# HGRN2 output path: gain and gate product moved ahead of the RMS reciprocal in the Vector engine's per-head schedule

A Trainium2 kernel in raw Bass, reviewed for correctness before it was run.

## The reference

~~~python
import jax, jax.numpy as jnp
from jax import lax
import numpy as np
D_MODEL = 4096
BATCH = 1
SEQ = 256
DEPTH = 1
CHUNK = 64
WINDOW = 128
WIN_CHUNKS = WINDOW // CHUNK
ATTN_HEAD_DIM = 128
ATTN_Q_HEADS = D_MODEL // 256
ATTN_KV_HEADS = ATTN_Q_HEADS // 4
ATTN_WIDTH = ATTN_Q_HEADS * ATTN_HEAD_DIM
KV_WIDTH = ATTN_KV_HEADS * ATTN_HEAD_DIM
HGRN_HEADS = D_MODEL // 256
HGRN_EXPAND = 128
HGRN_HEAD_V = 128
HGRN_WIDTH = HGRN_HEADS * HGRN_EXPAND
HGRN_V_WIDTH = HGRN_HEADS * HGRN_HEAD_V
SPLITS = (ATTN_WIDTH, KV_WIDTH, KV_WIDTH, ATTN_WIDTH,
          HGRN_WIDTH, HGRN_WIDTH, HGRN_V_WIDTH, HGRN_V_WIDTH,
          D_MODEL, D_MODEL)
N_IN = int(sum(SPLITS))
SPLIT_POINTS = tuple(int(p) for p in np.cumsum(SPLITS)[:-1])
EPS = 1e-6
kernel_name = "hybrid_swa_sink_hgrn2_gated_merge"
def rmsnorm(x, gain):
    xf = x.astype(jnp.float32)
    y = xf * lax.rsqrt(jnp.mean(xf * xf, axis=-1, keepdims=True) + EPS)
    return (y * gain.astype(jnp.float32)).astype(x.dtype)
def _band(t, n_chunks):
    parts = [jnp.pad(t, ((0, 0), (j, 0), (0, 0), (0, 0), (0, 0)))[:, :n_chunks]
             for j in range(WIN_CHUNKS - 1, -1, -1)]
    return jnp.concatenate(parts, axis=2)
def window_sink_attention(q, k, v, sinks):
    B, S, _ = q.shape
    n_chunks = S // CHUNK
    grp = ATTN_Q_HEADS // ATTN_KV_HEADS
    qc = q.reshape(B, n_chunks, CHUNK, ATTN_KV_HEADS, grp, ATTN_HEAD_DIM)
    kb = _band(k.reshape(B, n_chunks, CHUNK, ATTN_KV_HEADS, ATTN_HEAD_DIM), n_chunks)
    vb = _band(v.reshape(B, n_chunks, CHUNK, ATTN_KV_HEADS, ATTN_HEAD_DIM), n_chunks)
    scale = ATTN_HEAD_DIM ** -0.5
    scores = jnp.einsum('bnckgd,bnmkd->bnkgcm', qc, kb).astype(jnp.float32) * scale
    shift = jnp.repeat(jnp.arange(WIN_CHUNKS - 1, -1, -1), CHUNK)
    valid = (jnp.arange(n_chunks)[:, None] - shift[None, :]) >= 0
    scores = jnp.where(valid[None, :, None, None, None, :], scores, -jnp.inf)
    sink = sinks.astype(jnp.float32).reshape(1, 1, ATTN_KV_HEADS, grp, 1, 1)
    m = jnp.maximum(jnp.max(scores, axis=-1, keepdims=True), sink)
    p = jnp.exp(scores - m)
    p = p / (jnp.sum(p, axis=-1, keepdims=True) + jnp.exp(sink - m))
    o = jnp.einsum('bnkgcm,bnmkd->bnckgd', p.astype(v.dtype), vb)
    return o.reshape(B, S, ATTN_WIDTH)
def hgrn2_chunkwise(q, f, i, lb):
    B, S, _ = q.shape
    n_chunks = S // CHUNK
    qf = jax.nn.silu(q.astype(jnp.float32))
    fg = lb + (1.0 - lb) * jax.nn.sigmoid(f.astype(jnp.float32))
    kf = 1.0 - fg
    gf = jnp.log(fg)
    vf = i.astype(jnp.float32)
    def to_chunks(t, d):
        return t.reshape(B, n_chunks, CHUNK, HGRN_HEADS, d).transpose(1, 0, 3, 2, 4)
    causal = jnp.tril(jnp.ones((CHUNK, CHUNK), dtype=bool))
    def step(state, xs):
        qc, kc, gc, vc = xs
        G = jnp.cumsum(gc, axis=2)
        diff = G[:, :, :, None, :] - G[:, :, None, :, :]
        decay = jnp.exp(jnp.where(causal[:, :, None], diff, -jnp.inf))
        attn = jnp.einsum('bhtk,bhsk,bhtsk->bhts', qc, kc, decay)
        o = (jnp.einsum('bhts,bhsv->bhtv', attn, vc)
             + jnp.einsum('bhtk,bhkv->bhtv', qc * jnp.exp(G), state))
        G_last = G[:, :, -1:, :]
        state = (jnp.exp(G_last[:, :, 0, :])[..., None] * state
                 + jnp.einsum('bhsk,bhsv->bhkv', kc * jnp.exp(G_last - G), vc))
        return state, o
    s0 = jnp.zeros((B, HGRN_HEADS, HGRN_EXPAND, HGRN_HEAD_V), jnp.float32)
    _, o = lax.scan(step, s0, (to_chunks(qf, HGRN_EXPAND), to_chunks(kf, HGRN_EXPAND),
                               to_chunks(gf, HGRN_EXPAND), to_chunks(vf, HGRN_HEAD_V)))
    return o.transpose(1, 0, 3, 2, 4).reshape(B, S, HGRN_HEADS, HGRN_HEAD_V)
def setup_inputs(seed: int = 0) -> dict:
    key = jax.random.key(seed)
    ks = jax.random.split(key, 10)
    f32 = jnp.float32
    x = jax.random.normal(ks[0], (BATCH, SEQ, D_MODEL), f32)
    norm_gain = 1.0 + 0.02 * jax.random.normal(ks[1], (DEPTH, D_MODEL), f32)
    w_in = jax.random.normal(ks[2], (DEPTH, D_MODEL, N_IN), f32) * D_MODEL ** -0.5
    attn_sinks = 0.5 * jax.random.normal(ks[3], (DEPTH, ATTN_Q_HEADS), f32)
    lb_logits = jax.random.normal(ks[4], (DEPTH + 1, HGRN_WIDTH), f32)
    hgrn_norm_gain = 1.0 + 0.02 * jax.random.normal(ks[5], (DEPTH, HGRN_V_WIDTH), f32)
    w_up_attn = jax.random.normal(ks[6], (DEPTH, ATTN_WIDTH, D_MODEL), f32) * ATTN_WIDTH ** -0.5
    w_up_hgrn = jax.random.normal(ks[7], (DEPTH, HGRN_V_WIDTH, D_MODEL), f32) * HGRN_V_WIDTH ** -0.5
    w_out = jax.random.normal(ks[8], (DEPTH, D_MODEL, D_MODEL), f32) * D_MODEL ** -0.5
    final_norm_gain = 1.0 + 0.02 * jax.random.normal(ks[9], (D_MODEL,), f32)
    return {"x": x, "norm_gain": norm_gain, "w_in": w_in, "attn_sinks": attn_sinks,
            "lb_logits": lb_logits, "hgrn_norm_gain": hgrn_norm_gain,
            "w_up_attn": w_up_attn, "w_up_hgrn": w_up_hgrn, "w_out": w_out,
            "final_norm_gain": final_norm_gain}
def reference(x, norm_gain, w_in, attn_sinks, lb_logits, hgrn_norm_gain,
              w_up_attn, w_up_hgrn, w_out, final_norm_gain):
    B, S, _ = x.shape
    lower_bounds = jnp.cumsum(jax.nn.softmax(lb_logits.astype(jnp.float32), axis=0), axis=0)
    for l in range(DEPTH):
        h = rmsnorm(x, norm_gain[l])
        proj = jnp.einsum('bsd,dn->bsn', h, w_in[l])
        qa, ka, va, za, qb, fb, ib, zb, ga, gb = jnp.split(proj, SPLIT_POINTS, axis=-1)
        a = window_sink_attention(qa, ka, va, attn_sinks[l]) * jax.nn.silu(za)
        ob = hgrn2_chunkwise(qb, fb, ib, lower_bounds[l])
        ob = ob * lax.rsqrt(jnp.mean(ob * ob, axis=-1, keepdims=True) + EPS)
        ob = ob.reshape(B, S, HGRN_V_WIDTH) * hgrn_norm_gain[l].astype(jnp.float32)
        b = ob.astype(x.dtype) * jax.nn.silu(zb)
        y = (jax.nn.sigmoid(ga) * jnp.einsum('bsc,cd->bsd', a, w_up_attn[l])
             + jax.nn.sigmoid(gb) * jnp.einsum('bsc,cd->bsd', b, w_up_hgrn[l]))
        x = x + jnp.einsum('bsd,de->bse', y, w_out[l])
    return rmsnorm(x, final_norm_gain)
_drawn_inputs = setup_inputs
def setup_inputs(seed=0):
    import zlib
    import numpy as np
    out = dict(_drawn_inputs(seed))
    spreads = {}
    factors = {'norm_gain': 5.871, 'attn_sinks': 8.0, 'hgrn_norm_gain': 8.0, 'final_norm_gain': 2.81}
    for name, (base, spread) in spreads.items():
        noise = np.random.default_rng([zlib.crc32(name.encode()), seed]).standard_normal(out[name].shape)
        drawn = base * np.exp(spread * noise) if base else spread * noise
        out[name] = __import__('jax').numpy.asarray(drawn.astype(out[name].dtype))
    for name, factor in factors.items():
        out[name] = (out[name] * factor).astype(out[name].dtype)
    return out
~~~

## The kernel before

This version passed the check below.

Parts that the change does not touch are left out, as marked.

~~~python
from contextlib import ExitStack
import concourse.bass as bass
from concourse import mybir
P = 128
F32 = mybir.dt.float32
F32R = mybir.dt.float32r
ALU = mybir.AluOpType
ACT = mybir.ActivationFunctionType
AX_X = mybir.AxisListType.X
SEQ = 256
TT = SEQ // P
D = 4096
KT = D // P
HD = 128
HEADS = 16
KVH = 4
GH = 4
GROUPS = HEADS // GH
CHUNK = 64
CHUNKS = SEQ // CHUNK
BLK = GH * HD
WID = HEADS * HD
UT = WID // P
NB = D // BLK
EPS = 1e-6
SCALE = float(HD) ** -0.5
C_QA, C_KA, C_VA, C_ZA = 0, WID, WID + KVH * HD, WID + 2 * KVH * HD
C_QB = C_ZA + WID
C_FB, C_IB, C_ZB = C_QB + WID, C_QB + 2 * WID, C_QB + 3 * WID
C_GA = C_ZB + WID
C_GB = C_GA + D
HALVES = [CHUNK // 2 >> i for i in range(6)]
NL = len(HALVES)
L_G, L_END = NL, NL + 1
T_LEV = 0
T_AM = T_LEV + (NL + 1) * P
T_SCAN = T_AM + P + SEQ
T_ID = T_SCAN + SEQ
T_MEAN = T_ID + P
T_ALL = T_MEAN + P
RING = 4
N_HG = GROUPS * 4 * KT
N_KV = N_HG + 2 * KT
N_AT = N_KV + GROUPS * 2 * KT
N_GATE = 2 * KT + 2 * UT
N_MERGE = N_AT + NB * N_GATE
Y_AT = [0, 2] + [GH * (j - 1) for j in range(2, NB)]
# ... lines 48 to 54 left out
def build(nc, x, norm_gain, w_in, attn_sinks, lb_logits, hgrn_norm_gain, w_up_attn, w_up_hgrn,
          w_out, final_norm_gain, tables, out):
    ctx = ExitStack()
    with ctx:
        def sb(name, shape, dt=F32):
            return ctx.enter_context(nc.sbuf_tensor(name, shape, dt))
        def sem(name):
            return ctx.enter_context(nc.semaphore(name))
# ... lines 63 to 73 left out
        tab = sb("tab", [P, T_ALL])
        vec = sb("vec", [P, 80])
        lb = sb("lb", [P, HEADS])
        oml = sb("oml", [P, HEADS])
# ... lines 78 to 100 left out
        osq, q = at(q, "osq", [P, SEQ])
        rs, q = at(q, "rs", [P, SEQ])
        bb1, q = at(q, "bb1", [P, SEQ])
        bb2, q = at(q, "bb2", [P, SEQ])
        assert q <= b2
        x_in, q = at(region_base, "x_in", [P, TT, D])
# ... lines 107 to 127 left out
        acc = ctx.enter_context(nc.psum_tensor("acc", [P, 2, 2 * BLK], F32))
        lev = ctx.enter_context(nc.psum_tensor("lev", [P, 2 * 512], F32))
        mis = ctx.enter_context(nc.psum_tensor("mis", [P, 512], F32))
        outp = ctx.enter_context(nc.psum_tensor("outp", [P, 512], F32))
# ... lines 132 to 143 left out
        sig_f_done = sem("sig_f_done")
        silu_done, i_copied, kv_copied, qa_copied = sem("silu_done"), sem("i_copied"), sem("kv_copied"), sem("qa_copied")
        fg_done, kf_done, ln_done, g_done = sem("fg_done"), sem("kf_done"), sem("ln_done"), sem("g_done")
        dec_args, dec_done, dec_mul, iv_done = sem("dec_args"), sem("dec_done"), sem("dec_mul"), sem("iv_done")
        kd_tr, kd_copied, levels_done = sem("kd_tr"), sem("kd_copied"), sem("levels_done")
        masked, att_done, kv_done = sem("masked"), sem("att_done"), sem("kv_done")
        st_done = [sem(f"st_done{i}") for i in range(CHUNKS - 1)]
        ho_done, osq_done, mean_done, root_done, rs_done = sem("ho_done"), sem("osq_done"), sem("mean_done"), sem("root_done"), sem("rs_done")
        bb1_done, bb2_done, b_hi_done, b_lo_done = sem("bb1_done"), sem("bb2_done"), sem("b_hi_done"), sem("b_lo_done")
        qvw_done, score_done, s_masked, mx_done, negm_done = sem("qvw_done"), sem("score_done"), sem("s_masked"), sem("mx_done"), sem("negm_done")
        p_exp, den_done, rden_done, p_norm = sem("p_exp"), sem("den_done"), sem("rden_done"), sem("p_norm")
# ... lines 155 to 173 left out
        def diag_scores(t):
            return lev[:, t * 512 + NL * CHUNK:t * 512 + NL * CHUNK + P]
        spots = [lev[:, 0:512], lev[:, 512:1024], mis[:, :], outp[:, :]]
        kv_spot = [mis[:, 0:HD], outp[:, SEQ:SEQ + HD], mis[:, HD:2 * HD]]
        def heads(slot):
            return proj[:, bass.ds(slot, 1), :].rearrange("p one (h t) -> p (one h) t", h=GH)
        def flat(slot):
            return proj[:, bass.ds(slot, 1), :].rearrange("p one n -> p (one n)")
        def rows(slot):
            return proj[:, bass.ds(slot, 1), :].rearrange("p one (t n) -> p (one t) n", t=TT)
        block = ctx.enter_context(nc.Block())
        @block.sync
        def _(sp):
# ... lines 187 to 196 left out
            def load_steps(n, w, col, steps, first=0):
                with sp.Fori(0, steps // (2 * RING)) as c:
                    for r in range(RING):
                        sp.wait_ge(lo_ready, c * (2 * RING) + n(2 * r - 2 * RING + 2))
                        sp.dma_start(raw[:, r, :, :], w[:, bass.ds(c * (2 * RING) + (first + 2 * r), 2), bass.ds(col, BLK)]
                                     ).then_inc(w_landed[r], 16)
            def load_first(w, col):
                for r in range(RING):
                    sp.dma_start(raw[:, r, :, :], w[:, 2 * r:2 * r + 2, bass.ds(col, BLK)]).then_inc(w_landed[r], 16)
                sp.dma_start(tab[:, 0:T_ID], tables[:, 0:T_ID]).then_inc(tab_in, 16)
                with sp.Fori(1, KT // (2 * RING)) as c:
                    for r in range(RING):
                        sp.wait_ge(lo_ready, c * (2 * RING) + (2 * r - 2 * RING + 2))
                        sp.dma_start(raw[:, r, :, :], w[:, bass.ds(c * (2 * RING) + 2 * r, 2), bass.ds(col, BLK)]
                                     ).then_inc(w_landed[r], 16)
            load_first(w_in_r, C_FB)
# ... lines 213 to 228 left out
            def load_tail(n, par):
                cols = bass.ds(n * BLK, BLK)
                sp.dma_start(xr[:, :, cols], x_rows[:, :, cols]).then_inc(xr_in[par], 16)
                sp.dma_start(fgain[:, cols], fgain_rows[:, cols]).then_inc(xr_in[par], 16)
# ... lines 233 to 250 left out
        def _(pe):
# ... lines 252 to 276 left out
            def levels(t):
# ... lines 278 to 281 left out
                return tok
            def hgrn_side(k, hd, slot, b):
                if k == 14:
                    pe.wait_ge(dec_mul, hd(1))
# ... lines 286 to 288 left out
                if k == 14 or k == 18:
                    t = (k - 14) // 4
                    tok = levels(t)
                    nc.tensor.matmul(diag_scores(t), kf[:, tok], heads(slot + 1)[:, b, tok],
                                     start=True, stop=True).then_inc(levels_done, 1)
                if k == 18:
# ... lines 295 to 301 left out
                if k == 22:
                    pe.wait_ge(att_done, hd(0) * 2 + 2)
                    pe.wait_ge(st_done[-1], hd(1))
                    for t in range(TT):
                        nc.tensor.matmul(outp[:, t * P:(t + 1) * P], iv[:, t, :], at_m[:, t, :], start=True, stop=False)
                        for c in range(max(1, 2 * t), 2 * t + 2):
                            cols = slice(c * CHUNK, (c + 1) * CHUNK)
                            m = nc.tensor.matmul(outp[:, cols], state[:, c - 1, :], qg[:, cols],
                                                 start=False, stop=c == 2 * t + 1)
                    m.then_inc(ho_done, 1)
                if k == 24:
                    pe.wait_ge(osq_done, hd(1))
                    nc.tensor.matmul(outp[:, SEQ:2 * SEQ], tab[:, T_MEAN:T_MEAN + P], osq[:, :],
                                     start=True, stop=True).then_inc(mean_done, 1)
            def attn_side(k, hd, g):
                if k == 1:
                    pe.wait_ge(qvw_done, hd(1))
                    keys = k_att[:, bass.ds(g, 1), :].rearrange("p one t -> p (one t)")
                    nc.tensor.matmul(lev[:, 0:P], qw[:, 0:P], keys[:, 0:P], start=True, stop=True)
                    nc.tensor.matmul(lev[:, P:P + SEQ], qw[:, P:SEQ], keys, start=True, stop=True).then_inc(score_done, 1)
# ... lines 322 to 326 left out
                if k == 11:
                    pe.wait_ge(pt_copied, hd(1))
                    nc.tensor.matmul(outp[:, 0:P], vw[:, 0, :], p_t[:, 0, :], start=True, stop=True)
                    nc.tensor.matmul(outp[:, P:SEQ], vw[:, 0, :], p_t[:, 1, :], start=True, stop=False)
                    nc.tensor.matmul(outp[:, P:SEQ], vw[:, 1, :], p_t[:, 2, :], start=False, stop=True).then_inc(pv_done, 1)
            pe.wait_ge(vec_in, 48)
            pe.wait_ge(ident_in, 16)
            nc.tensor.transpose(outp[:, 0:80], vrow[0:80, :], ident[0:80, 0:80]).then_inc(vec_tr, 1)
            def input_pair(p):
                pe.wait_ge(x_scaled, p + 1)
# ... lines 337 to 347 left out
                m.then_inc(x_tr, 1)
            def hgrn_group(n, g, hd, slot, side):
                before = [(i_copied, g), (silu_done, g * 2), (sig_f_done, g + 1), (silu_done, g * 2 + 1)]
                for b in range(4):
                    free = before[b] if side or b >= 2 else None
                    for k in range(KT):
# ... lines 354 to 360 left out
                        if side:
                            hgrn_side(k, lambda i, b=b: hd(b + i), slot, b)
                        elif b == 0 and k % 2 == 0 and k // 2 + 3 < KT // 2:
                            input_pair(k // 2 + 3)
# ... lines 365 to 370 left out
            n = count(N_HG)
            before = [(i_copied, GROUPS), (silu_done, 2 * GROUPS), (kv_copied, 1), (kv_copied, 2)]
            for b in range(4):
                for k in range(KT):
# ... lines 375 to 381 left out
            def attn_blocks(n, hd, g):
                before = [(qa_copied, g + 1), (silu_done, g + (2 * GROUPS + 1))]
                for b in range(2):
                    for k in range(KT):
# ... lines 386 to 390 left out
            def merge(n, j, side):
                before = [(qa_copied, GROUPS), (silu_done, 3 * GROUPS)] if side else [(ya_done, j), (yb_part, j)]
                for k in range(2 * KT):
                    step_t(n, k, k // KT, h_hi, h_lo, k % KT, k % KT == KT - 1, before[k // KT])
# ... lines 395 to 416 left out
        def _(act):
# ... lines 418 to 423 left out
            def silu(dst, par, n_end):
                act.wait_ge(pe_done, n_end)
                nc.scalar.activation(dst, acc[:, par, :], ACT.Silu).then_inc(silu_done, 1)
            def hgrn_epilogue(b, par, n_end, slot):
                if b == 2:
                    act.wait_ge(pe_done, n_end)
                    nc.scalar.activation(flat(slot + 2), acc[:, par, :], ACT.Copy).then_inc(i_copied, 1)
                elif b == 0:
                    act.wait_ge(pe_done, n_end)
                    nc.scalar.activation(flat(slot), acc[:, par, :], ACT.Sigmoid).then_inc(sig_f_done, 1)
                else:
                    silu(flat(slot + b), par, n_end)
            def hgrn_side(k, hd, g1, slot, b):
                if k == 11:
                    if b == 0:
                        act.wait_ge(i_copied, g1)
                    nc.scalar.activation(iv[:, :, :], rows(slot + 2)[:, :, b * HD:(b + 1) * HD], ACT.Copy).then_inc(iv_done, 1)
                if k == 2:
                    act.wait_ge(fg_done, hd(1))
# ... lines 443 to 451 left out
                if k == 24:
                    act.wait_ge(ho_done, hd(1))
                    nc.scalar.activation(osq[:, :], outp[:, 0:SEQ], ACT.Square).then_inc(osq_done, 1)
                if k == 26:
                    act.wait_ge(mean_done, hd(1))
                    nc.scalar.activation(rs[:, :], outp[:, SEQ:2 * SEQ], ACT.Sqrt, bias=eps_t[:, :]).then_inc(root_done, 1)
                if k == 31:
                    act.wait_ge(bb2_done, hd(1))
                    nc.scalar.activation(b_hi[:, bass.ds(hd(0), 1), :].rearrange("p one t -> p (one t)"), bb2[:, :], ACT.Copy
                                         ).then_inc(b_hi_done, 1)
            def attn_side(k, hd, g):
                if k == 5:
                    act.wait_ge(negm_done, hd(1))
                    cuts = (slice(0, P), slice(P, P + SEQ))
                    for t in range(TT):
                        nc.scalar.activation(s_sb[:, cuts[t]], s_sb[:, cuts[t]], ACT.Exp, bias=negm[:, t:t + 1],
                                             accum_out=rowsum[:, t:t + 1])
                    nc.scalar.activation(esink[:, 0:TT], negm[:, 0:TT], ACT.Exp, bias=sink[:, bass.ds(hd(0), 1)]).then_inc(p_exp, 1)
                if k == 10:
                    act.wait_ge(p_tr, hd(1))
                    nc.scalar.activation(p_t[:, :, :], mis[:, 0:3 * P].rearrange("p (i t) -> p i t", i=3), ACT.Copy).then_inc(pt_copied, 1)
                if k == 14:
                    act.wait_ge(aa_done, hd(1))
                    nc.scalar.activation(a_hi[:, bass.ds(hd(0), 1), :].rearrange("p one t -> p (one t)"), aa[:, :], ACT.Copy
                                         ).then_inc(a_hi_done, 1)
            def attn_load(k, hd, g, qslot, b):
                if k == 0:
                    act.wait_ge(qa_copied, g + 1)
                    act.wait_ge(kv_copied, 2)
                    nc.scalar.activation(qw[:, :], heads(qslot)[:, b, :], ACT.Copy, scale=SCALE)
                    nc.scalar.activation(vw[:, :, :], v_att[:, :, bass.ds(g * HD, HD)], ACT.Copy).then_inc(qvw_done, 1)
            act.wait_ge(sink_in, 16)
            act.wait_ge(eps_set, 1)
# ... lines 485 to 500 left out
            def input_pair(p):
                act.wait_ge(x_tr, p + 1)
                for i in range(2):
                    kt = 2 * p + i
                    m = nc.scalar.activation(h_hi[:, kt, :], spots[p % 4][:, i * SEQ:(i + 1) * SEQ], ACT.Copy, scale=vec[:, kt:kt + 1])
                m.then_inc(h_hi_done, 1)
            round_step(count(0), 0, fresh=True)
            round_step(count(0), 1, fresh=True)
            input_pair(0)
            def hgrn_group(n, hd, g, slot, prev_slot, side, first=False):
                for b in range(4):
                    for k in range(KT):
# ... lines 513 to 523 left out
                        if k == 12 and not (first and b == 0):
                            pb = (b - 1) % 4
                            hgrn_epilogue(pb, pb % 2, n(b * KT), slot if b else prev_slot)
                        if side:
                            hgrn_side(k, lambda i, b=b: hd(b + i), g, prev_slot, b)
# ... lines 529 to 569 left out
                        if k == 7:
                            silu(flat(((GROUPS - 1) % 2) * 2 + 1), 1, n(0))
                        attn_side(k % 16, lambda i: h0 + i, GROUPS - 1)
                    if k == KT + 8:
                        act.wait_ge(pe_done, n(KT))
                        nc.scalar.activation(flat(j), acc[:, 0, :], ACT.Sigmoid).then_inc(sig_a_done, 1)
                    if k == 2 * KT + 3:
                        act.wait_ge(pe_done, n(2 * KT))
                        nc.scalar.activation(sig_b[:, :, :], acc[:, 1, :].rearrange("p (h t) -> p h t", h=GH), ACT.Sigmoid).then_inc(sig_b_done, 1)
            merge(count(N_AT), 0, True)
            with act.Fori(1, NB) as j:
                merge(count(N_AT, N_GATE, j), j, False)
            def project(n, first, a):
                for b in range(2):
                    for k in range(KT):
                        if first and b == 0 and k in Y_AT:
                            j = Y_AT.index(k)
                            act.wait_ge(y_done, j + 1)
                            nc.scalar.activation(h_hi[:, j * GH:(j + 1) * GH, :], heads(j), ACT.Copy).then_inc(y_hi_done, 1)
                        round_step(n, b * KT + k)
                        if k == 6 and not (first and b == 0):
                            squares(a(b - 1))
            def squares(i):
                for t in range(TT):
                    act.wait_ge(res_done, i * 2 + (t + 1))
                    m = nc.scalar.activation(sq_o[:, :], xr[:, t, bass.ds(i * BLK, BLK)], ACT.Square,
                                             accum_out=ssq[:, t, bass.ds(i, 1)])
                    m.then_inc(rsq_done, 1)
                    act.wait_ge(rsq_done, i * 2 + (t + 1))
            project(count(N_MERGE), True, count(0))
            with act.Fori(1, NB // 2) as m:
                project(count(N_MERGE, 2 * KT, m), False, count(0, 2, m))
            nc.scalar.activation(small[:, 6:7], eps_t[:, :], ACT.Sqrt)
            squares(NB - 1)
            act.wait_ge(fs_sum, 1)
            nc.scalar.activation(small[:, 2:4], small[:, 0:2], ACT.Sqrt, scale=1.0 / D, bias=eps_t[:, :]).then_inc(fs_root, 1)
            act.wait_ge(fs_rs, 1)
            act.wait_ge(gained, NB)
            for i in range(4):
                cols = slice(i * (D // 4), (i + 1) * (D // 4))
                nc.scalar.activation(xr[:, 1, cols], xr[:, 1, cols], ACT.Copy, scale=small[:, 5:6]).then_inc(fin_s, 1)
        @block.vector
        def _(dve):
            def rest_step(n, k):
                dve.wait_ge(hi_ready, n(k + 1))
                nc.vector.tensor_tensor(w_lo[:, k % RING, :], raw[:, (k // 2) % RING, k % 2, :],
                                        w_hi[:, k % RING, :].bitcast(F32), ALU.subtract).then_inc(lo_ready, 1)
            def hgrn_side(k, hd, f_count, z_count, slot, b):
                if k == 0:
                    dve.wait_ge(sig_f_done, f_count)
                    dve.wait_ge(lb_ready, 2)
                    f = heads(slot)[:, b, :]
                    nc.vector.tensor_scalar(fg[:, :], f, oml[:, bass.ds(hd(0), 1)], lb[:, bass.ds(hd(0), 1)], ALU.mult, ALU.add).then_inc(fg_done, 1)
                    dve.wait_ge(fg_done, hd(1))
                    nc.vector.tensor_scalar(kf[:, :], fg[:, :], -1.0, 1.0, ALU.mult, ALU.add).then_inc(kf_done, 1)
                if k == 3:
                    dve.wait_ge(ln_done, hd(1))
                    nc.vector.tensor_tensor_scan(g_view, tab[:, T_SCAN:T_SCAN + SEQ], gl[:, :], 0.0, ALU.mult, ALU.add).then_inc(g_done, 1)
                if k in (4, 5, 6):
                    if k == 4:
                        dve.wait_ge(g_done, hd(1))
                    for i in (2 * (k - 4), 2 * (k - 4) + 1):
                        m = HALVES[i]
                        gv = g_view.rearrange("p (c two m) -> p c two m", two=2, m=m)
                        dv = decay[:, i, :].rearrange("p (c two m) -> p c two m", two=2, m=m)
                        mid = gv[:, :, 0, m - 1:m].broadcast_to([P, SEQ // (2 * m), m])
                        nc.vector.tensor_tensor(dv[:, :, 0, :], mid, gv[:, :, 0, :], ALU.subtract)
                        nc.vector.tensor_tensor(dv[:, :, 1, :], gv[:, :, 1, :], mid, ALU.subtract)
                    if k == 6:
                        gv = g_view.rearrange("p (c t) -> p c t", t=CHUNK)
                        end = gv[:, :, CHUNK - 1:CHUNK].broadcast_to([P, CHUNKS, CHUNK])
                        nc.vector.tensor_tensor(decay[:, L_END, :].rearrange("p (c t) -> p c t", t=CHUNK), end, gv,
                                                ALU.subtract).then_inc(dec_args, 1)
                if k in (10, 11, 12, 13):
                    qh = heads(slot + 1)[:, b, :]
                    if k in (10, 12):
                        dve.wait_ge(dec_done, hd(0) * 2 + (k - 8) // 2)
                    if k == 10:
                        dve.wait_ge(kf_done, hd(1))
                        dve.wait_ge(silu_done, z_count - 1)
                    for i in (() if k == 13 else (2 * (k - 10), 2 * (k - 10) + 1)):
                        m = HALVES[i]
                        dv = decay[:, i, :].rearrange("p (c two m) -> p c two m", two=2, m=m)
                        kv = kf[:, :].rearrange("p (c two m) -> p c two m", two=2, m=m)
                        qv = qh.rearrange("p (c two m) -> p c two m", two=2, m=m)
                        nc.vector.tensor_tensor(dv[:, :, 0, :], dv[:, :, 0, :], kv[:, :, 0, :], ALU.mult)
                        nc.vector.tensor_tensor(dv[:, :, 1, :], dv[:, :, 1, :], qv[:, :, 1, :], ALU.mult)
                    if k == 13:
                        nc.vector.tensor_tensor(qg[:, :], g_view, qh, ALU.mult)
                        nc.vector.tensor_tensor(decay[:, L_END, :], decay[:, L_END, :], kf[:, :], ALU.mult).then_inc(dec_mul, 1)
                if k in (16, 20):
                    t = (k - 16) // 4
                    dve.wait_ge(levels_done, hd(0) * 2 + (t + 1))
                    for i in range(NL):
                        own = late_half(tab[:, T_LEV + i * P:T_LEV + (i + 1) * P], i)
                        nc.vector.tensor_tensor(late_half(lev_m[:, i, :], i), level_scores(t, i), own, ALU.mult)
                    nc.vector.tensor_tensor(lev_m[:, NL, :], diag_scores(t), tab[:, T_LEV + NL * P:T_LEV + (NL + 1) * P],
                                            ALU.mult).then_inc(masked, 1)
                if k in (17, 21):
                    t = (k - 17) // 4
                    dve.wait_ge(masked, hd(0) * 2 + (t + 1))
                    nc.vector.tensor_reduce(at_m[:, t, :], lev_m[:, :, :].rearrange("p l t -> p t l"), AX_X, ALU.add).then_inc(att_done, 1)
                if k == 21:
                    dve.wait_ge(kv_done, hd(1))
                    nc.vector.tensor_copy(state[:, 0, :], kv_spot[0]).then_inc(st_done[0], 1)
                    for c in range(1, CHUNKS - 1):
                        dve.wait_ge(st_done[c - 1], hd(1))
                        end = g_view[:, c * CHUNK + CHUNK - 1:c * CHUNK + CHUNK]
                        nc.vector.scalar_tensor_tensor(state[:, c, :], state[:, c - 1, :], end, kv_spot[c],
                                                       ALU.mult, ALU.add).then_inc(st_done[c], 1)
                if k in (27, 28):
                    dve.wait_ge(root_done, hd(1))
                    tok = slice((k - 27) * P, (k - 26) * P)
                    nc.vector.reciprocal(rs[:, tok], rs[:, tok]).then_inc(rs_done, 1)
                if k == 29:
                    dve.wait_ge(rs_done, hd(0) * 2 + 2)
                    nc.vector.scalar_tensor_tensor(bb1[:, :], outp[:, 0:SEQ], vec[:, bass.ds(hd(64), 1)], rs[:, :],
                                                   ALU.mult, ALU.mult).then_inc(bb1_done, 1)
                if k == 30:
                    dve.wait_ge(bb1_done, hd(1))
                    dve.wait_ge(silu_done, z_count)
                    nc.vector.tensor_tensor(bb2[:, :], bb1[:, :], heads(slot + 3)[:, b, :], ALU.mult).then_inc(bb2_done, 1)
                if k == 31:
                    dve.wait_ge(b_hi_done, hd(1))
                    hi = b_hi[:, bass.ds(hd(0), 1), :].rearrange("p one t -> p (one t)").bitcast(F32)
                    nc.vector.tensor_tensor(b_lo[:, bass.ds(hd(0), 1), :].rearrange("p one t -> p (one t)"), bb2[:, :], hi,
                                            ALU.subtract).then_inc(b_lo_done, 1)
            def attn_side(k, hd, z_count, zslot, b):
                cuts = (slice(0, P), slice(P, P + SEQ))
                if k == 3:
                    dve.wait_ge(score_done, hd(1))
                    nc.vector.tensor_tensor(s_sb[:, :], lev[:, 0:P + SEQ], tab[:, T_AM:T_AM + P + SEQ], ALU.add).then_inc(s_masked, 1)
                if k == 4:
                    dve.wait_ge(s_masked, hd(1))
                    nc.vector.reduce_max(mx[:, 0:1], s_sb[:, cuts[0]], AX_X)
                    nc.vector.reduce_max(mx[:, 1:2], s_sb[:, cuts[1]], AX_X).then_inc(mx_done, 1)
                    dve.wait_ge(mx_done, hd(1))
                    nc.vector.tensor_scalar(negm[:, 0:TT], mx[:, 0:TT], sink[:, bass.ds(hd(0), 1)], -1.0, ALU.max, ALU.mult
                                            ).then_inc(negm_done, 1)
                if k == 6:
                    dve.wait_ge(p_exp, hd(1))
                    nc.vector.tensor_tensor(den[:, 0:TT], rowsum[:, 0:TT], esink[:, 0:TT], ALU.add).then_inc(den_done, 1)
                    dve.wait_ge(den_done, hd(1))
                    nc.vector.reciprocal(rden[:, 0:TT], den[:, 0:TT]).then_inc(rden_done, 1)
                if k == 7:
                    dve.wait_ge(rden_done, hd(1))
                    nc.vector.tensor_scalar(s_sb[:, cuts[0]], s_sb[:, cuts[0]], rden[:, 0:1], None, ALU.mult)
                    nc.vector.tensor_scalar(s_sb[:, cuts[1]], s_sb[:, cuts[1]], rden[:, 1:2], None, ALU.mult).then_inc(p_norm, 1)
                if k == 13:
                    dve.wait_ge(pv_done, hd(1))
                    dve.wait_ge(silu_done, z_count)
                    nc.vector.tensor_tensor(aa[:, :], outp[:, 0:SEQ], heads(zslot)[:, b, :], ALU.mult).then_inc(aa_done, 1)
                if k == 15:
                    dve.wait_ge(a_hi_done, hd(1))
                    hi = a_hi[:, bass.ds(hd(0), 1), :].rearrange("p one t -> p (one t)").bitcast(F32)
                    nc.vector.tensor_tensor(a_lo[:, bass.ds(hd(0), 1), :].rearrange("p one t -> p (one t)"), aa[:, :], hi,
                                            ALU.subtract).then_inc(a_lo_done, 1)
            nc.vector.memset(eps_t[:, :], EPS).then_inc(eps_set, 1)
            dve.wait_ge(vec_tr, 1)
            nc.vector.tensor_copy(vec[:, :], outp[:, 0:80]).then_inc(vec_ready, 1)
            for t in range(TT):
                dve.wait_ge(x_landed[2 * t + 1], 16)
                last = x_in[:, t, 3 * (D // 4):D]
                if t:
                    dve.wait_ge(xsq_v, 1)
                nc.vector.scalar_tensor_tensor(sq_v[:, :], last, 1.0, last, ALU.mult, ALU.mult,
                                               accum_out=small[:, 12 + 3 * t:13 + 3 * t]).then_inc(xsq_v, 1)
            dve.wait_ge(xsq, 4)
            dve.wait_ge(xsq_v, 2)
            nc.vector.tensor_reduce(small[:, 4:6], small[:, 10:16].rearrange("p (t part) -> p t part", part=3), AX_X, ALU.add
                                    ).then_inc(xs_sum, 1)
            dve.wait_ge(xs_root, 1)
            nc.vector.reciprocal(small[:, 8:10], small[:, 6:8]).then_inc(xs_rs, 1)
            dve.wait_ge(xs_rs, 1)
            def scale_pair(p):
                cols = slice(2 * p * P, 2 * (p + 1) * P)
                for t in range(1 if p < 3 else TT):
                    m = nc.vector.tensor_scalar(x_in[:, t, cols], x_in[:, t, cols], small[:, 8 + t:9 + t], None, ALU.mult)
                m.then_inc(x_scaled, 1)
            def input_pair(p):
                dve.wait_ge(h_hi_done, p + 1)
                for i in range(2):
                    kt = 2 * p + i
                    m = nc.vector.scalar_tensor_tensor(h_lo[:, kt, :], spots[p % 4][:, i * SEQ:(i + 1) * SEQ], vec[:, kt:kt + 1],
                                                       h_hi[:, kt, :].bitcast(F32), ALU.mult, ALU.subtract)
                m.then_inc(h_lo_done, 1)
            for p in range(3):
                scale_pair(p)
            rest_step(count(0), 0)
            rest_step(count(0), 1)
            dve.wait_ge(vec_ready, 1)
            input_pair(0)
            def lower_bound(k):
                if k == 1:
                    dve.wait_ge(sink_in, 16)
                    dve.wait_ge(tab_in, 16)
                    l0, l1 = vec[:, 32:48], vec[:, 48:64]
                    nc.vector.tensor_tensor(lbw[:, 32:48], l0, l1, ALU.max).then_inc(lb_chain, 1)
                    dve.wait_ge(lb_chain, 1)
                    nc.vector.tensor_tensor(lbw[:, 0:16], l0, lbw[:, 32:48], ALU.subtract)
                    nc.vector.tensor_tensor(lbw[:, 16:32], l1, lbw[:, 32:48], ALU.subtract).then_inc(lb_chain, 1)
                if k == 8:
                    dve.wait_ge(lb_exp, 1)
                    nc.vector.tensor_tensor(lbw[:, 48:64], lbw[:, 0:16], lbw[:, 16:32], ALU.add).then_inc(lb_chain, 1)
                    dve.wait_ge(lb_chain, 3)
                    nc.vector.reciprocal(lbw[:, 64:80], lbw[:, 48:64]).then_inc(lb_chain, 1)
                    dve.wait_ge(lb_chain, 4)
                    nc.vector.tensor_tensor(lb[:, :], lbw[:, 0:16], lbw[:, 64:80], ALU.mult).then_inc(lb_ready, 1)
                    dve.wait_ge(lb_ready, 1)
                    nc.vector.tensor_scalar(oml[:, :], lb[:, :], -1.0, 1.0, ALU.mult, ALU.add).then_inc(lb_ready, 1)
            def hgrn_group(n, hd, g, prev_slot, side):
                for b in range(4):
                    for k in range(KT):
                        if not side and b == 0 and k % 2 == 0 and k // 2 + 1 < KT // 2:
                            if k // 2 + 3 < KT // 2:
                                scale_pair(k // 2 + 3)
                            input_pair(k // 2 + 1)
                        if not side and b == 0:
                            if k + 2 < KT:
                                rest_step(n, k + 2)
                        else:
                            rest_step(n, b * KT + k)
                        if not side and b == 1:
                            lower_bound(k)
                        if not side and b == 1 and k == 0:
                            dve.wait_ge(h_lo_done, KT // 2)
                            nc.vector.memset(lev_m[:, :, :], 0.0)
                        if side:
                            hgrn_side(k, lambda i, b=b: hd(b + i), g, g * 2, prev_slot, b)
            hgrn_group(count(0), None, 0, 4, False)
            with dve.Fori(1, GROUPS) as g:
                hgrn_group(count(0, 4 * KT, g), count(-GH, GH, g), g, ((g + 1) % 2) * 4, True)
# ... lines 802 to 815 left out
            def merge(n, j, side):
                for k in range(N_GATE):
# ... lines 818 to 823 left out
                    if k == 2 * KT + UT + 3:
                        dve.wait_ge(pe_done, n(2 * KT + UT))
                        dve.wait_ge(sig_a_done, j + 1)
                        nc.vector.tensor_tensor(flat(j), flat(j), acc[:, 0, :], ALU.mult).then_inc(ya_done, 1)
            def add_b(j, n_end):
                dve.wait_ge(pe_done, n_end)
                dve.wait_ge(sig_b_done, j + 1)
                sb_flat = sig_b[:, :, :].rearrange("p h t -> p (h t)")
                nc.vector.tensor_tensor(sb_flat, sb_flat, acc[:, 1, :], ALU.mult).then_inc(yb_part, 1)
                dve.wait_ge(yb_part, j + 1)
                dve.wait_ge(ya_done, j + 1)
# ... lines 835 to 838 left out
            def residual(i, par, n_end):
                dve.wait_ge(pe_done, n_end)
                cols = bass.ds(i * BLK, BLK)
                for t in range(TT):
                    nc.vector.tensor_tensor(xr[:, t, cols], xr[:, t, cols], acc[:, par, t * BLK:(t + 1) * BLK], ALU.add
                                            ).then_inc(res_done, 1)
            def apply_gain(i):
                dve.wait_ge(rsq_done, i * 2 + 2)
                cols = bass.ds(i * BLK, BLK)
                gv = fgain[:, cols].unsqueeze(1).broadcast_to([P, TT, BLK])
                nc.vector.tensor_tensor(xr[:, :, cols], xr[:, :, cols], gv, ALU.mult).then_inc(gained, 1)
            def project(n, first, a):
                for b in range(2):
                    for k in range(KT):
                        if first and b == 0 and k in Y_AT:
                            j = Y_AT.index(k)
                            dve.wait_ge(y_hi_done, j + 1)
                            nc.vector.tensor_tensor(h_lo[:, j * GH:(j + 1) * GH, :], heads(j),
                                                    h_hi[:, j * GH:(j + 1) * GH, :].bitcast(F32), ALU.subtract).then_inc(y_lo_done, 1)
                        rest_step(n, b * KT + k)
# ... lines 859 to 878 left out
            for i in range(4):
                cols = slice(i * (D // 4), (i + 1) * (D // 4))
                nc.vector.tensor_scalar(xr[:, 0, cols], xr[:, 0, cols], small[:, 4:5], None, ALU.mult).then_inc(fin_v, 1)
_INS = ["x", "norm_gain", "w_in", "attn_sinks", "lb_logits", "hgrn_norm_gain", "w_up_attn", "w_up_hgrn",
        "w_out", "final_norm_gain"]
# ... lines 884 to 901 left out
def kernel(**inputs):
# ... lines 903 to 908 left out
    for name in _INS:
        a = _np.ascontiguousarray(inputs[name])
        arrays[f"in_{name}_dram"] = a
        args.append(nc.dram_tensor(f"in_{name}_dram", a.shape, _mybir.dt.from_np(a.dtype), kind="ExternalInput").ap())
    arrays["tables_dram"] = constant_tables(_np)
    args.append(nc.dram_tensor("tables_dram", (P, T_ALL), _mybir.dt.float32, kind="ExternalInput").ap())
    args.append(nc.dram_tensor("out_0_dram", (1, SEQ, D), _mybir.dt.float32, kind="ExternalOutput").ap())
# ... lines 916 to 919 left out
~~~

## The change

The change shortens the tail of each HGRN head. The Vector engine multiplies the head output by the norm gain and by the silu gate at step 25, while the mean of squares and its root are still being computed. Once the reciprocal root `rs` is ready, only one SBUF multiply at step 29 remains before the head is handed on for splitting into high and low parts. The product is the same with its factors reordered, and step 30 becomes free.

~~~diff
--- before.py
+++ after.py
@@ -676,20 +676,21 @@
                         dve.wait_ge(st_done[c - 1], hd(1))
                         end = g_view[:, c * CHUNK + CHUNK - 1:c * CHUNK + CHUNK]
                         nc.vector.scalar_tensor_tensor(state[:, c, :], state[:, c - 1, :], end, kv_spot[c],
                                                        ALU.mult, ALU.add).then_inc(st_done[c], 1)
+                if k == 25:
+                    dve.wait_ge(ho_done, hd(1))
+                    dve.wait_ge(silu_done, z_count)
+                    nc.vector.scalar_tensor_tensor(bb1[:, :], outp[:, 0:SEQ], vec[:, bass.ds(hd(64), 1)], heads(slot + 3)[:, b, :],
+                                                   ALU.mult, ALU.mult).then_inc(bb1_done, 1)
                 if k in (27, 28):
                     dve.wait_ge(root_done, hd(1))
                     tok = slice((k - 27) * P, (k - 26) * P)
                     nc.vector.reciprocal(rs[:, tok], rs[:, tok]).then_inc(rs_done, 1)
                 if k == 29:
                     dve.wait_ge(rs_done, hd(0) * 2 + 2)
-                    nc.vector.scalar_tensor_tensor(bb1[:, :], outp[:, 0:SEQ], vec[:, bass.ds(hd(64), 1)], rs[:, :],
-                                                   ALU.mult, ALU.mult).then_inc(bb1_done, 1)
-                if k == 30:
                     dve.wait_ge(bb1_done, hd(1))
-                    dve.wait_ge(silu_done, z_count)
-                    nc.vector.tensor_tensor(bb2[:, :], bb1[:, :], heads(slot + 3)[:, b, :], ALU.mult).then_inc(bb2_done, 1)
+                    nc.vector.tensor_tensor(bb2[:, :], bb1[:, :], rs[:, :], ALU.mult).then_inc(bb2_done, 1)
                 if k == 31:
                     dve.wait_ge(b_hi_done, hd(1))
                     hi = b_hi[:, bass.ds(hd(0), 1), :].rearrange("p one t -> p (one t)").bitcast(F32)
                     nc.vector.tensor_tensor(b_lo[:, bass.ds(hd(0), 1), :].rearrange("p one t -> p (one t)"), bb2[:, :], hi,
~~~

## The check

The check is the build for the chip, then a run in the instruction-level simulator with its race detector on. The run must end, and the outputs must be finite and agree with the reference within bounds. The ways it can end:

A. it passes
B. a data race: two accesses to the same memory (SBUF, PSUM or DRAM) that nothing orders, a PSUM bank conflict among them
C. a semaphore race: a wait that different increments can meet, or an increment or clear that is not ordered with a wait and can change what the wait sees
D. deadlock or hang: instructions wait on each other for ever, whether the build finds the cycle, the simulator stops, or the run times out
E. NaN or inf turns up in an output or on the way
F. wrong values: finite, but they differ from the reference by more than the check allows
G. a read of memory that was never written or still holds another tile's data, or an access out of bounds
H. the build refuses the kernel: no space, an operand or instruction that the hardware rules do not allow, or a check of the builder such as low-precision accumulation
I. the chip stops the program with an error

## The review, before the run

**PSUM bank `outp`, the main risk.** `outp` is `[P, 512]` F32, so it is 2048 bytes per partition, exactly one bank. Its users in one head from step 22 on are:

- PE at k=22 writes columns 0:256 and raises `ho_done`.
- ACT at k=24 waits for `ho_done` and reads columns 0:256 (Square).
- PE at k=24 waits for `osq_done` and writes columns 256:512 (`outp[:, SEQ:2 * SEQ]`, `start=True`).
- ACT at k=26 waits for `mean_done` and reads columns 256:512.
- DVE reads columns 0:256 for `bb1`.

Before the change the DVE read came after `rs_done`, which follows `root_done`, `mean_done` and `osq_done`. Every access to the bank formed one chain. Now the read follows only `dve.wait_ge(ho_done, hd(1))` and `silu_done`.

*DVE against ACT Square.* DVE's `rest_step` at k=25 first waits for `hi_ready` at n(26) within the block. That comes from ACT's rounding step 25. If the omitted ACT lines round step k before `hgrn_side(k)`, Square at k=24 precedes that rounding in ACT's in-order queue. The pair is then ordered, indirectly.

*DVE against the PE mean matmul.* Nothing visible orders these.

- DVE has no wait on `mean_done` before k=25. The first wait that implies it comes at k=27.
- With `RING = 4`, reuse of slot 25 % 4 should show only that PE finished step 21, not step 24.
- In the other direction, the mean matmul waits for `osq_done` and for weights through step 24. It does not wait for `bb1_done`.

So a PE write and a DVE read of one bank, on all 128 partitions, are unordered. The columns are disjoint (256:512 against 0:256), so no byte is shared. The Trainium skill's "PSUM — Partial Sum Buffer" page says the conflict unit is bank by 32-partition quadrant, and that disjoint columns still collide. The rest of the kernel respects this: `lev` uses one bank per `t`, and adjacent entries of `kv_spot` lie in different banks.

The window is roughly as follows. After `ho_done`, PE still has steps 23 and 24 before the mean. ACT has a Square and one rounding, then DVE has one subtraction before `bb1`. The two accesses fall close together, and only engine speed separates them. This place deserves the least trust.

**ACT root read against DVE.** ACT at k=26 reads columns 256:512 after `mean_done`. DVE's read is not ordered with that either, because k=27 is the first DVE wait on `root_done`. This is a second pair in the same bank.

**`bb1` in SBUF.** It is written at k=25 and read at k=29 behind `bb1_done >= hd(1)`, with one increment per head. The next head's write follows the k=31 wait on `b_hi_done`, which needs `bb2_done`. Safe.

**`rs`.** Two reciprocals raise `rs_done` to `hd(0) * 2 + 2`, and `bb2` waits for that value at k=29. Safe.

**Gate `heads(slot + 3)`.** It is still behind `silu_done >= z_count`. For b=0 the silu is issued by ACT at k=12, well before DVE's k=25. The read only moves earlier, so slot reuse is no worse.

**Deadlock.** PE's `ho_done` at k=22 needs `att_done` and `st_done` from DVE k=21. DVE runs its step-25 `rest_step` before the new wait, so PE is not starved. No cycle is visible.

**`bb2_done`, `b_hi_done`, `b_lo_done`.** Their counts are unchanged and ACT still waits at k=31.

**Operand rules.** The new `scalar_tensor_tensor` has one PSUM input, one SBUF input and one pointer scalar, all `[P, 256]` or `[P, 1]` and starting at partition 0. Register-held offsets on several operands already occur in the `fg` instruction. Safe.

**Numerics.** Only the order of the fp32 factors changes. The mean matmul's `start=True` clears written-bits and leaves the data in columns 0:256, and the earlier version read those columns after that same matmul. Safe.

What remains is whether the race detector judges PSUM by bank or by bytes. By bank it reports PE's mean write against DVE's `bb1` read. By bytes the version passes.

Chances: A 21%, B 72%, C 1%, D 2%, E 0%, F 1%, G 1%, H 1%, I 1%.

Forecast: B

## The result

The version failed with a data race.

~~~text
PsumBankConflict: PSUM bank conflict (core 0): DVE READ(outp) and the earlier PE WRITE(outp) both use PSUM bank 7, partitions 0-31, and nothing orders them: the earlier instruction is PE instruction #1734 and engine DVE is only synchronized with PE instructions through #1709. Two engines may not access one 2048-byte PSUM bank within the same 32-partition quadrant at the same time, reads included and whether or not their bytes overlap (here partitions 0-127 on PE and 0-127 on DVE): the bank is one single-ported RAM per partition and the hardware does not arbitrate. On trn2 the NEFF runs to completion and NRT reports TRAINIUM_NC_ERROR_TYPE_PSUM_COLLISION (NRT_EXEC_COMPLETED_WITH_ERR, code 1004), a colliding read can return corrupted data and a colliding Activation or DVE write is mostly dropped; measured for every pairing of a PE write, an Activation read or write and a DVE read or write in one block, clean across quadrants and across banks. Order the two with a semaphore wait, or put them on different banks. (neuron-cc's scheduler fences such pairs, in a pass concourse does not run; Tile serializes the accesses to each PSUM bank.)
Prior Instruction I-3509 :  PE Matmult wait:S[osq_done]>=R[PE_tmp_3301] out=[dt.float32@outp_set+256:[[512, 128], [1, 256]]] in=[dt.float32@osq_63_set:[[256, 128], [1, 256]], dt.float32@tab_set+1664:[[1792, 128], [1, 128]]] start_tensor_calc=True stop_tensor_calc=True tile_size=(128, 128) tile_position=(0, 0)  update:S[mean_done]++1
Current Instruction I-15560 : DVE TensorScalarPtr out=[dt.float32@bb1_65_set:[[256, 128], [1, 256]]] in=[dt.float32@outp_set:[[512, 128], [1, 256]], dt.float32@vec_set:R[DVE_tmp_15565][[80, 128], [1, 1]], dt.float32@proj_73_set:R[DVE_tmp_15573][[8192, 128], [1, 256]]] op0=AluOpType.mult reverse0=False op1=AluOpType.mult reverse1=False apply_transpose=False is_tensor_scalar_addr=False is_scalar_tensor_tensor=True is_tensor_tensor_scan=False negate_second_output=False  update:S[bb1_done]++1
~~~

## The repair

A later version passed the same check. Against the failing version:

~~~diff
--- before.py
+++ after.py
@@ -305,19 +305,19 @@
                     for t in range(TT):
                         nc.tensor.matmul(outp[:, t * P:(t + 1) * P], iv[:, t, :], at_m[:, t, :], start=True, stop=False)
                         for c in range(max(1, 2 * t), 2 * t + 2):
                             cols = slice(c * CHUNK, (c + 1) * CHUNK)
                             m = nc.tensor.matmul(outp[:, cols], state[:, c - 1, :], qg[:, cols],
                                                  start=False, stop=c == 2 * t + 1)
                     m.then_inc(ho_done, 1)
                 if k == 24:
                     pe.wait_ge(osq_done, hd(1))
-                    nc.tensor.matmul(outp[:, SEQ:2 * SEQ], tab[:, T_MEAN:T_MEAN + P], osq[:, :],
+                    nc.tensor.matmul(mis[:, 0:SEQ], tab[:, T_MEAN:T_MEAN + P], osq[:, :],
                                      start=True, stop=True).then_inc(mean_done, 1)
             def attn_side(k, hd, g):
                 if k == 1:
                     pe.wait_ge(qvw_done, hd(1))
                     keys = k_att[:, bass.ds(g, 1), :].rearrange("p one t -> p (one t)")
                     nc.tensor.matmul(lev[:, 0:P], qw[:, 0:P], keys[:, 0:P], start=True, stop=True)
                     nc.tensor.matmul(lev[:, P:P + SEQ], qw[:, P:SEQ], keys, start=True, stop=True).then_inc(score_done, 1)
                 if k == 8:
                     pe.wait_ge(p_norm, hd(1))
@@ -448,19 +448,19 @@
                 if k == 16:
                     act.wait_ge(kd_tr, hd(1))
                     nc.scalar.activation(kd_t[:, :, :], mis[:, 0:TT * P].rearrange("p (t d) -> p t d", t=TT), ACT.Copy
                                          ).then_inc(kd_copied, 1)
                 if k == 24:
                     act.wait_ge(ho_done, hd(1))
                     nc.scalar.activation(osq[:, :], outp[:, 0:SEQ], ACT.Square).then_inc(osq_done, 1)
                 if k == 26:
                     act.wait_ge(mean_done, hd(1))
-                    nc.scalar.activation(rs[:, :], outp[:, SEQ:2 * SEQ], ACT.Sqrt, bias=eps_t[:, :]).then_inc(root_done, 1)
+                    nc.scalar.activation(rs[:, :], mis[:, 0:SEQ], ACT.Sqrt, bias=eps_t[:, :]).then_inc(root_done, 1)
                 if k == 31:
                     act.wait_ge(bb2_done, hd(1))
                     nc.scalar.activation(b_hi[:, bass.ds(hd(0), 1), :].rearrange("p one t -> p (one t)"), bb2[:, :], ACT.Copy
                                          ).then_inc(b_hi_done, 1)
             def attn_side(k, hd, g):
                 if k == 5:
                     act.wait_ge(negm_done, hd(1))
                     cuts = (slice(0, P), slice(P, P + SEQ))
                     for t in range(TT):
@@ -672,19 +672,19 @@
                 if k == 21:
                     dve.wait_ge(kv_done, hd(1))
                     nc.vector.tensor_copy(state[:, 0, :], kv_spot[0]).then_inc(st_done[0], 1)
                     for c in range(1, CHUNKS - 1):
                         dve.wait_ge(st_done[c - 1], hd(1))
                         end = g_view[:, c * CHUNK + CHUNK - 1:c * CHUNK + CHUNK]
                         nc.vector.scalar_tensor_tensor(state[:, c, :], state[:, c - 1, :], end, kv_spot[c],
                                                        ALU.mult, ALU.add).then_inc(st_done[c], 1)
                 if k == 25:
-                    dve.wait_ge(ho_done, hd(1))
+                    dve.wait_ge(osq_done, hd(1))
                     dve.wait_ge(silu_done, z_count)
                     nc.vector.scalar_tensor_tensor(bb1[:, :], outp[:, 0:SEQ], vec[:, bass.ds(hd(64), 1)], heads(slot + 3)[:, b, :],
                                                    ALU.mult, ALU.mult).then_inc(bb1_done, 1)
                 if k in (27, 28):
                     dve.wait_ge(root_done, hd(1))
                     tok = slice((k - 27) * P, (k - 26) * P)
                     nc.vector.reciprocal(rs[:, tok], rs[:, tok]).then_inc(rs_done, 1)
                 if k == 29:
                     dve.wait_ge(rs_done, hd(0) * 2 + 2)
~~~

## Which parts matter

Each of these was run through the same check:

- only the part of the repair at lines 457 to 457 (from `nc.scalar.activation(rs[:, :], outp[:, SEQ:2 * SEQ], ACT.Sqrt, bias=ep`) of the failing version: failed with a data race, as before
- only the part of the repair at lines 681 to 681 (from `dve.wait_ge(ho_done, hd(1))`) of the failing version: failed with a data race, as before
- the repair without its part at lines 314 to 314 (from `nc.tensor.matmul(outp[:, SEQ:2 * SEQ], tab[:, T_MEAN:T_MEAN + P], osq[`) of the failing version: failed with a data race, as before
- the repair without its part at lines 681 to 681 (from `dve.wait_ge(ho_done, hd(1))`) of the failing version: passed the check

## Why

The fault is the new block at step 25: `dve.wait_ge(ho_done, hd(1))` followed by a read of `outp[:, 0:SEQ]` into `bb1`. It sits beside PE's step 24, which waits on `osq_done` and writes `outp[:, SEQ:2 * SEQ]`.

The columns do not overlap, but `outp` is `[P, 512]` F32, or 2048 bytes per partition, which is one bank. Counted in declaration order, `acc` fills four banks, `lev` two and `mis` one, so `outp` is the eighth. That is bank 7, as the message says.

The order within one head is:

1. PE finishes the head output at step 22 and raises `ho_done`.
2. ACT, after `ho_done`, squares columns 0:256 and raises `osq_done`.
3. PE, after `osq_done`, writes the mean into columns 256:512 and raises `mean_done`.
4. ACT, after `mean_done`, takes the root and raises `root_done`.

In the passing version the DVE read came at step 29, behind `rs_done`, which follows `root_done`. It therefore stood after all four events. In the failing version it needs only event 1, the silu gate and the waits that DVE passes before them, `rest_step`'s at step 25 included. DVE first waits on `root_done` at step 27, after its read, and the mean matmul does not wait for `bb1_done`. Event 3 and the DVE read are thus unordered in both directions.

The message names exactly this pair. The prior instruction writes `outp_set+256` under a wait on `osq_done` and updates `mean_done`. The current one reads `outp_set` and updates `bb1_done`. DVE was synchronized with PE through #1709, while the matmul is #1734.

The repair moves the mean to `mis[:, 0:SEQ]` (line 314) and makes ACT read the root's input there (line 457). The run of the repair without line 681 passed, so these two lines suffice.

They are a cure. PE no longer writes `outp` while DVE may read it, because the mean goes to another bank. `mis` is free at that point: its `kv_spot` columns are read by DVE at step 21, and PE waits on `st_done[-1]` at step 22 before the head output from which `osq_done` follows. At the other end, DVE waits on `root_done` at step 27, and PE's step 14 for the next head waits on `dec_mul`, which DVE raises later.

Within this repair line 314 is necessary, since the repair without it still raced. Line 457 alone leaves PE writing `outp`, and it raced too. Line 457 must accompany line 314, because ACT would otherwise take the root of columns the mean no longer fills. Line 314 alone is not run.

Line 457 also removes the ACT root read of `outp` at step 26, which had no visible order against the early DVE read. No message shown reports that pair.

Line 681, which waits on `osq_done` instead of `ho_done`, is not needed for the check. Alone it raced, because PE's mean write also follows `osq_done`: both then start from the same event, with nothing between them. It would order DVE's read after ACT's Square explicitly, but that pair passed without it.

The evidence does not settle which wait orders Square before the DVE read. The `hi_ready` wait in `rest_step` is the likely one, but the ACT lines that issue the rounding are left out. A repair of the failing version that keeps the mean in `outp` and delays the DVE read past `root_done` is not run; the version before the change, which kept the mean in `outp` and read behind `rs_done`, passed.

## On a chip

The fault would be real on trn2 wherever the two accesses overlap in time: the Trainium skill's "PSUM — Partial Sum Buffer" page reports that a PE write against a VectorE read in one bank and quadrant raises `PSUM_COLLISION` (status 1004), disjoint columns included, and that colliding reads mostly get wrong data. Whether these two instructions would overlap on hardware depends on engine timing, which nothing shown measures.

## The review in hindsight

The forecast was right, and so was the pair it named. The deciding step was to size `outp` as "exactly one bank" and then ask what orders each pair of users after the read moved ("Nothing visible orders these."), in both directions and against the old chain through `rs_done`. It also separated byte overlap from bank overlap: "The columns are disjoint (256:512 against 0:256), so no byte is shared."

Its estimate that ring reuse shows PE progress only to an earlier step agrees in direction with the message's #1709 against #1734. The exact step cannot be checked from the printed lines.

It judged the ACT Square to be ordered before DVE only "indirectly", on a condition about left-out lines. The passing run without line 681 supports that conclusion.

The doubt it left, bank or bytes, is answered by the tool text: the detector goes by bank and quadrant "whether or not their bytes overlap". No real flaw decides anything here.

## What to carry to other kernels

When a PSUM read is moved earlier, list every access to the whole 2 KiB bank, not only to the columns read, and check each pair on different engines for an order in one direction. A chain of later waits may have been ordering a neighbour in the bank by accident. Waiting on the same event that releases the other engine orders nothing between the two: here the `osq_done` wait alone still raced. Putting the independent result in another bank, with its reader moved too, cured it here; the users of that other bank need the same check.
